# Later loads moved to the GpSimd DMA queue, the second block's load split, and semaphore reset moved to the end

A Trainium2 kernel in Tile, reviewed for correctness before it was run.

## The reference

~~~python
import numpy as np
def setup_inputs():
    batch, seq, dim = 32, 512, 1024
    return {
        "x": np.random.randn(batch, seq, dim).astype(np.float32),
    }
def reference(x: np.ndarray) -> np.ndarray:
    relu_x = np.maximum(x, 0)
    return np.sum(relu_x, axis=-1).astype(np.float32)
import numpy as _np_drawn
_drawn = setup_inputs
def setup_inputs():
    _np_drawn.random.seed(223192317)
    return _drawn()
~~~

## The kernel before

This version passed the check below.

~~~python
import concourse.bass as bass
import concourse.tile as tile
from concourse import mybir
F32 = mybir.dt.float32
RELU = mybir.ActivationFunctionType.Relu
MAX, ADD = mybir.AluOpType.max, mybir.AluOpType.add
P = 128
ROWS = 16
NBUF = 3
TWO = [[16], [16], [16], [8, 8], [8, 8], [7, 7], []]
ACT = [0, 0, 0, 0, 0, 2, 9]
DVE = [0, 0, 0, 0, 0, 0, 7]
TAIL = [8, 4]
START_PIECE, END_PIECE = 280, 260
PIECES = [240, 244]
EARLY = 1
SOFT = (2, 3, 4, 5)
def kernel_body(tc: tile.TileContext, x: bass.AP, out: bass.AP):
    nc = tc.nc
    sems = Semaphores(tc)
    tc.close()
    tc.compile()
    nc.cur_bb = nc.bb_map[tc.start_bb_name]
    body = nc.cur_bb.bb.instructions
    ends = list(body)
    body.clear()
    n_stores = relu_sum(nc, sems, x, out)
    body.extend(ends)
    nc.cur_bb = nc.bb_map[tc.start_bb_name + "_end"]
    nc.cur_bb.bb.instructions.clear()
    nc.sync.wait_ge(sems.pool, 1)
    nc.sync.sem_clear(span(sems.act, sems.dve, sems.pool, *sems.hard))
    nc.sync.wait_ge(sems.stored, 16 * n_stores).then_inc(sems.stored, -16 * n_stores)
    open_without_barrier(tc, EARLY)
def span(*sems):
    nums = sorted(s.num for s in sems)
    assert nums[-1] - nums[0] + 1 == len(nums)
    return range(nums[0], nums[-1] + 1)
class Semaphores:
    def __init__(self, tc: tile.TileContext):
        n = len(TWO) + len(TAIL) + 2 + len(PIECES)
        self.soft = [tc.alloc_semaphore(f"load{i}") for i in SOFT]
        self.hard = [tc.alloc_semaphore(f"load{i}") for i in range(n) if i not in SOFT]
        soft, hard = iter(self.soft), iter(self.hard)
        self.loads = [next(soft if i in SOFT else hard) for i in range(n)]
        self.pool = tc.alloc_semaphore("pool")
        self.act = tc.alloc_semaphore("act")
        self.dve = tc.alloc_semaphore("dve")
        self.stored = tc.alloc_semaphore("stored")
def relu_sum(nc, sems: Semaphores, x: bass.AP, out: bass.AP):
    x_flat = x.flatten_outer_dims()
    N, D = x_flat.shape
    NT = N // P
    NB = len(TWO)
    assert N == P * NT == P * ROWS * (NB + 1)
    assert sum(TAIL) == ROWS - 4 and START_PIECE + END_PIECE + sum(PIECES) == D
    bufs = [nc.alloc_sbuf_tensor(f"io{i}", [P, ROWS, D], F32) for i in range(NBUF)]
    res = nc.alloc_sbuf_tensor("res", [P, NT], F32)
    extra = len(PIECES) + 1
    parts = [
        nc.alloc_sbuf_tensor(f"piece{i}", [P, w + extra * (i + 1 == len(PIECES))], F32)
        for i, w in enumerate(PIECES)
    ]
    N1 = P * ROWS
    xf = x_flat[:N1].rearrange("(p m) d -> p m d", p=P)
    xv = x_flat[N1:].rearrange("(p m) d -> p m d", p=P)
    o_flat = out.rearrange("b s -> (b s)")
    of = o_flat[:N1].rearrange("(p m) -> p m", p=P)
    ov = o_flat[N1:].rearrange("(p m) -> p m", p=P)
    def rows(m, n):
        if m < ROWS:
            return xf[:, m : m + n, :]
        return xv[:, m - ROWS : m - ROWS + n, :]
    def sums(m, n):
        if m < ROWS:
            return of[:, m : m + n], res[:, m : m + n]
        return ov[:, m - ROWS : m - ROWS + n], res[:, m : m + n]
    n_load = n_act = n_dve = n_store = 0
    def load(dst, src, after=None):
        nonlocal n_load
        if n_load in SOFT:
            dma = nc.gpsimd.dma_start(out=dst, in_=src, single_packet=True)
        else:
            dma = nc.sync.dma_start(out=dst, in_=src)
        if after:
            dma.wait_op(sems.dve, after[1], "sem-ge")
        dma.then_inc(sems.loads[n_load], 16)
        n_load += 1
        return sems.loads[n_load - 1]
    def store(m, n, act, dve):
        nonlocal n_store
        dst, src = sums(m, n)
        nc.sync.wait_ge(sems.act, act)
        nc.sync.dma_start(out=dst, in_=src).wait_op(sems.dve, dve, "sem-ge").then_inc(
            sems.stored, 16
        )
        n_store += 1
    def clamp(ap, loaded):
        nonlocal n_act
        if n_act == 0:
            nc.scalar.preload_act_table(RELU).wait_op(loaded, 16, "sem-ge")
            loaded = None
        i = nc.scalar.activation(out=ap, in_=ap, func=RELU)
        if loaded is not None:
            i.wait_op(loaded, 16, "sem-ge")
        i.then_inc(sems.act, 1)
        n_act += 1
    def total(ap, m, n):
        nonlocal n_dve
        nc.vector.tensor_reduce(
            out=res[:, m : m + n], in_=ap, axis=mybir.AxisListType.X, op=ADD
        ).wait_op(sems.act, n_act, "sem-ge").then_inc(sems.dve, 1)
        n_dve += 1
    def act_row(ap, accum_out, loaded):
        nonlocal n_act
        i = nc.scalar.activation(out=ap, in_=ap, func=RELU, accum_out=accum_out)
        if loaded is not None:
            i.wait_op(loaded, 16, "sem-ge")
        i.then_inc(sems.act, 1)
        n_act += 1
    def dve_row(ap, accum_out, loaded):
        nonlocal n_dve
        i = nc.vector.tensor_scalar(
            out=ap,
            in0=ap,
            scalar1=0.0,
            scalar2=None,
            op0=MAX,
            op1=ADD,
            accum_out=accum_out,
        )
        if loaded is not None:
            i.wait_op(loaded, 16, "sem-ge")
        i.then_inc(sems.dve, 1)
        n_dve += 1
    freed = []
    m = 0
    for j in range(NB):
        buf = bufs[j % NBUF]
        loaded = load(buf[:, :, :], rows(m, ROWS), j >= NBUF and freed[j - NBUF])
        c = 0
        act_waits = dve_waits = loaded
        for n in TWO[j]:
            clamp(buf[:, c : c + n, :], act_waits)
            total(buf[:, c : c + n, :], m + c, n)
            act_waits = None
            c += n
        for _ in range(ACT[j]):
            act_row(buf[:, c, :], res[:, m + c : m + c + 1], act_waits)
            act_waits = None
            c += 1
        for _ in range(DVE[j]):
            dve_row(buf[:, c, :], res[:, m + c : m + c + 1], dve_waits)
            dve_waits = None
            c += 1
        assert c == ROWS
        freed.append((n_act, n_dve))
        m += ROWS
    nc.gpsimd.wait_ge(sems.act, freed[SOFT[-1]][0])
    nc.gpsimd.wait_ge(sems.dve, freed[SOFT[-1]][1])
    for j in SOFT:
        nc.gpsimd.wait_ge(sems.loads[j], 16)
    nc.gpsimd.dma_reset(span(*sems.soft))
    nc.gpsimd.sem_clear(span(*sems.soft))
    nc.gpsimd.sem_inc(sems.pool, 1)
    buf = bufs[NB % NBUF]
    c = 0
    for n in TAIL:
        loaded = load(
            buf[:, c : c + n, :], rows(m, n), None if c else freed[NB - NBUF]
        )
        for i in range(n):
            if i % 2 == 0 or (n == 8 and i == 7):
                act_row(buf[:, c, :], res[:, m : m + 1], loaded if i == 0 else None)
            else:
                dve_row(buf[:, c, :], res[:, m : m + 1], loaded if i == 1 else None)
            c += 1
            m += 1
    flat = buf[:, :, :].rearrange("p c d -> p (c d)")
    src = rows(m, 4).rearrange("p c d -> p (c d)")
    at = c * D
    split = 2 * D
    b = split + START_PIECE
    end = split + D - END_PIECE
    last, w = parts[-1], PIECES[-1]
    others = [last[:, w + i : w + i + 1] for i in range(extra)]
    loaded = load(flat[:, at : at + b], src[:, :b])
    act_row(buf[:, c, :], res[:, m : m + 1], loaded)
    sums_act = n_act
    dve_row(buf[:, c + 1, :], res[:, m + 1 : m + 2], loaded)
    sums_dve = n_dve
    dve_row(flat[:, at + split : at + b], others[0], None)
    loaded = load(flat[:, at + end : at + 4 * D], src[:, end:])
    act_row(buf[:, c + 3, :], res[:, m + 3 : m + 4], loaded)
    dve_row(flat[:, at + end : at + 3 * D], others[1], loaded)
    arrived = []
    for part, n in zip(parts, PIECES):
        arrived.append(load(part[:, :n], src[:, b : b + n]))
        b += n
    assert b == end
    store(0, ROWS, *freed[0])
    store(ROWS, NT - ROWS - 2, sums_act, sums_dve)
    for i in range(len(PIECES) - 1):
        dve_row(parts[i][:, :], others[2 + i], arrived[i])
    nc.vector.wait_ge(arrived[-1], 16)
    nc.vector.tensor_scalar(
        out=last[:, :],
        in0=last[:, :],
        scalar1=0.0,
        scalar2=None,
        op0=MAX,
        op1=ADD,
        accum_out=res[:, NT - 2 : NT - 1],
    ).wait_op(sems.dve, n_dve, "sem-ge").then_inc(sems.dve, 1)
    n_dve += 1
    store(NT - 2, 2, n_act, n_dve)
    return n_store
def open_without_barrier(tc: tile.TileContext, n_loads: int):
    SP = mybir.EngineType.SP
    blocks = tc.nc.main_func.blocks
    opening = blocks[0].instructions
    body = next(b for b in blocks if b.name == tc.start_bb_name).instructions
    for i in list(opening):
        if isinstance(i, (mybir.InstDrain, mybir.InstEventSemaphore)):
            opening.remove(i)
    loads = [i for i in body if i.engine == SP][:n_loads]
    for i in loads:
        assert isinstance(i, mybir.InstDMACopy)
        body.remove(i)
    at = next(n for n, i in enumerate(opening) if i.engine == SP)
    opening[at:at] = loads
_INS = ['x']
_OUTS = [((32, 512), 'float32')]
def kernel(**inputs):
    import numpy as _np
    import concourse.bacc as _bacc
    import concourse.tile as _tile
    from concourse import mybir as _mybir
    from concourse.bass_utils import run_bass_kernel_spmd as _run
    nc = _bacc.Bacc("TRN2", target_bir_lowering=False, num_devices=1)
    arrays, args = {}, []
    for name in _INS:
        a = _np.ascontiguousarray(inputs[name])
        if a.dtype.kind in "iu":
            a = a.astype(_np.int64)
        arrays[f"in_{name}_dram"] = a
        args.append(nc.dram_tensor(f"in_{name}_dram", a.shape, _mybir.dt.from_np(a.dtype), kind="ExternalInput").ap())
    for i, (shape, dtype) in enumerate(_OUTS):
        dt = _mybir.dt.from_np(_np.dtype(dtype))
        args.append(nc.dram_tensor(f"out_{i}_dram", shape, dt, kind="ExternalOutput").ap())
    with _tile.TileContext(nc) as tc:
        kernel_body(tc, *args)
    r = _run(nc, [arrays], core_ids=[0])
    got = tuple(r.results[0][f"out_{i}_dram"] for i in range(len(_OUTS)))
    return got[0]
~~~

## The change

The first block and a second block split into 14 and 2 rows stay on the sync queue, and every later load is issued from GpSimd as a single packet. GpSimd starts once the 14-row load has landed, so its first DMA follows the hardware-queue loads closely. Because GpSimd now carries the last pieces too, its DMA reset and semaphore clear move to the end of the program. There they should overlap the last vector instruction and the final store, and `pool` then lets sync clear the rest.

~~~diff
--- before.py
+++ after.py
@@ -13,9 +13,10 @@
 TAIL = [8, 4]
 START_PIECE, END_PIECE = 280, 260
 PIECES = [240, 244]
 EARLY = 1
-SOFT = (2, 3, 4, 5)
+SHARE = 2
+HARD = 3
 def kernel_body(tc: tile.TileContext, x: bass.AP, out: bass.AP):
     nc = tc.nc
     sems = Semaphores(tc)
     tc.close()
@@ -28,25 +29,24 @@
     body.extend(ends)
     nc.cur_bb = nc.bb_map[tc.start_bb_name + "_end"]
     nc.cur_bb.bb.instructions.clear()
     nc.sync.wait_ge(sems.pool, 1)
-    nc.sync.sem_clear(span(sems.act, sems.dve, sems.pool, *sems.hard))
+    nc.sync.sem_clear(span(*sems.hard))
+    nc.sync.sem_clear(span(sems.act, sems.dve, sems.pool))
     nc.sync.wait_ge(sems.stored, 16 * n_stores).then_inc(sems.stored, -16 * n_stores)
     open_without_barrier(tc, EARLY)
 def span(*sems):
     nums = sorted(s.num for s in sems)
     assert nums[-1] - nums[0] + 1 == len(nums)
     return range(nums[0], nums[-1] + 1)
 class Semaphores:
     def __init__(self, tc: tile.TileContext):
-        n = len(TWO) + len(TAIL) + 2 + len(PIECES)
-        self.soft = [tc.alloc_semaphore(f"load{i}") for i in SOFT]
-        self.hard = [tc.alloc_semaphore(f"load{i}") for i in range(n) if i not in SOFT]
-        soft, hard = iter(self.soft), iter(self.hard)
-        self.loads = [next(soft if i in SOFT else hard) for i in range(n)]
-        self.pool = tc.alloc_semaphore("pool")
+        n = len(TWO) + 1 + len(TAIL) + 2 + len(PIECES)
+        self.loads = [tc.alloc_semaphore(f"load{i}") for i in range(n)]
+        self.soft, self.hard = self.loads[HARD:], self.loads[:HARD]
         self.act = tc.alloc_semaphore("act")
         self.dve = tc.alloc_semaphore("dve")
+        self.pool = tc.alloc_semaphore("pool")
         self.stored = tc.alloc_semaphore("stored")
 def relu_sum(nc, sems: Semaphores, x: bass.AP, out: bass.AP):
     x_flat = x.flatten_outer_dims()
     N, D = x_flat.shape
@@ -77,9 +77,11 @@
         return ov[:, m - ROWS : m - ROWS + n], res[:, m : m + n]
     n_load = n_act = n_dve = n_store = 0
     def load(dst, src, after=None):
         nonlocal n_load
-        if n_load in SOFT:
+        if n_load >= HARD:
+            if n_load == HARD:
+                nc.gpsimd.wait_ge(sems.loads[1], 16)
             dma = nc.gpsimd.dma_start(out=dst, in_=src, single_packet=True)
         else:
             dma = nc.sync.dma_start(out=dst, in_=src)
         if after:
@@ -136,9 +138,15 @@
     freed = []
     m = 0
     for j in range(NB):
         buf = bufs[j % NBUF]
-        loaded = load(buf[:, :, :], rows(m, ROWS), j >= NBUF and freed[j - NBUF])
+        if j == 1:
+            n = ROWS - SHARE
+            first = load(buf[:, :n, :], rows(m, n))
+            loaded = load(buf[:, n:, :], rows(m + n, SHARE))
+            nc.scalar.wait_ge(first, 16)
+        else:
+            loaded = load(buf[:, :, :], rows(m, ROWS), j >= NBUF and freed[j - NBUF])
         c = 0
         act_waits = dve_waits = loaded
         for n in TWO[j]:
             clamp(buf[:, c : c + n, :], act_waits)
@@ -155,15 +163,8 @@
             c += 1
         assert c == ROWS
         freed.append((n_act, n_dve))
         m += ROWS
-    nc.gpsimd.wait_ge(sems.act, freed[SOFT[-1]][0])
-    nc.gpsimd.wait_ge(sems.dve, freed[SOFT[-1]][1])
-    for j in SOFT:
-        nc.gpsimd.wait_ge(sems.loads[j], 16)
-    nc.gpsimd.dma_reset(span(*sems.soft))
-    nc.gpsimd.sem_clear(span(*sems.soft))
-    nc.gpsimd.sem_inc(sems.pool, 1)
     buf = bufs[NB % NBUF]
     c = 0
     for n in TAIL:
         loaded = load(
@@ -213,8 +214,15 @@
         accum_out=res[:, NT - 2 : NT - 1],
     ).wait_op(sems.dve, n_dve, "sem-ge").then_inc(sems.dve, 1)
     n_dve += 1
     store(NT - 2, 2, n_act, n_dve)
+    nc.gpsimd.wait_ge(sems.act, n_act)
+    nc.gpsimd.wait_ge(sems.dve, n_dve - 1)
+    for sem in sems.loads[HARD:n_load]:
+        nc.gpsimd.wait_ge(sem, 16)
+    nc.gpsimd.dma_reset(span(*sems.soft))
+    nc.gpsimd.sem_clear(span(*sems.soft))
+    nc.gpsimd.sem_inc(sems.pool, 1)
     return n_store
 def open_without_barrier(tc: tile.TileContext, n_loads: int):
     SP = mybir.EngineType.SP
     blocks = tc.nc.main_func.blocks
~~~

## The check

The check is the build for the chip, then a run in the instruction-level simulator with its race detector on. The run must end, and the outputs must be finite and agree with the reference within bounds. The ways it can end:

A. it passes
B. a data race: two accesses to the same memory (SBUF, PSUM or DRAM) that nothing orders, a PSUM bank conflict among them
C. a semaphore race: a wait that different increments can meet, or an increment or clear that is not ordered with a wait and can change what the wait sees
D. deadlock or hang: instructions wait on each other for ever, whether the build finds the cycle, the simulator stops, or the run times out
E. NaN or inf turns up in an output or on the way
F. wrong values: finite, but they differ from the reference by more than the check allows
G. a read of memory that was never written or still holds another tile's data, or an access out of bounds
H. the build refuses the kernel: no space, an operand or instruction that the hardware rules do not allow, or a check of the builder such as low-precision accumulation
I. the chip stops the program with an error

## The review, before the run

**Load numbering.** The count is 7 + 1 + 2 + 2 + 2 = 14. Block 0 is load 0, block 1 is loads 1 and 2, and blocks 2 to 6 are loads 3 to 7. The tail is loads 8 and 9, the last four rows are loads 10 and 11, and the pieces are loads 12 and 13. With `HARD = 3`, GpSimd issues loads 3 to 13, so `sems.soft` holds 11 semaphores. Each semaphore serves one DMA, so no two transfers share a count. The early SP instruction is still load 0.

**Split block.** Rows 0..13 and 14..15 are disjoint and cover the buffer. `nc.scalar.wait_ge(first, 16)` precedes the clamp, which itself waits on load 2. The vector total waits on `act`. Safe.

**Buffer reuse.** Loads 4, 5, 6 and 7 wait for `dve` 1, 2, 3 and 5. Load 8 reuses `bufs[1]` and waits for `freed[4]`, which is `dve` 7. In blocks 0 to 4 each total waits for its clamp, so the `dve` count covers the ScalarE writes as well. Block 5's two ScalarE-only rows are in `bufs[2]`, which is never reloaded. Loads 9 to 11 follow load 8 on the same in-order issuer, and the piece buffers are fresh. Safe.

**Deadlock.** The GpSimd waits depend only on earlier loads and compute. The final waits come after all eleven DMAs have been issued. No cycle was found.

**Spans and shapes.** The allocation order is loads, `act`, `dve`, `pool`, so the three spans are contiguous if numbers are handed out consecutively, as the old spans already required. Source slices match destinations: 2328, 1284, 240 and 244 elements, with 244 going into a 247-wide tensor. The three partial sums fill the rest. The arithmetic is unchanged.

**Descriptor load.** More transfers use the software ring, but the largest shape already passed there with `single_packet=True`. A ring limit is a small risk.

**Sync's clears.** The last store waits for the full `n_dve` and `n_act`, and sync then waits for `pool`. GpSimd's wait on `loads[1]` precedes its `pool` increment. The clears of `hard`, `act`, `dve` and `pool` are therefore ordered after their waiters.

**GpSimd's clear, the least trusted place.** GpSimd clears loads 3 to 13, so every wait on those semaphores must be ordered before the clear. ScalarE's waits are covered by `wait_ge(sems.act, n_act)`. Vector's waits on loads 7 to 12 belong to instructions whose increments are covered by `nc.gpsimd.wait_ge(sems.dve, n_dve - 1)`.

Load 13 is different. Vector waits for it with `nc.vector.wait_ge(arrived[-1], 16)`, immediately before the final `tensor_scalar`. Only that final instruction's increment, which brings `dve` to `n_dve`, proves that the wait has passed. The count `n_dve - 1` comes from the row over `parts[0]`, which precedes the wait in program order.

Suppose `dve` is already at `n_dve - 1` when load 13 reaches 16. Vector and GpSimd then wait on the same semaphore for the same value. GpSimd may pass, run `dma_reset`, and execute `sem_clear(span(*sems.soft))`. No edge shows that Vector has already seen 16, and a Vector that looked late would find zero and stall for ever.

GpSimd's own wait on load 13 orders the clear after the DMA's increments, not after Vector's wait. The `pool` handshake comes later and does not help. The old version cleared the last piece's semaphore from sync, after a store that waited for all of `n_dve`, so it had the missing edge.

In simulated time Vector probably wakes before the reset and clear finish, so the values should be right and an actual hang is unlikely. A detector working from ordering edges should report the clear against the wait. The case for passing is that the detector might judge by simulated time only.

Chances: A 0.29, B 0.04, C 0.57, D 0.03, E 0.01, F 0.01, G 0.01, H 0.03, I 0.01.

Forecast: C

## The result

The version failed with a semaphore race.

~~~text
SemaphoreRace: Pool (I-178) clears semaphore 113:load13 from 16 to 0 and is not ordered after DVE (I-160)'s wait for it >= 16, which this update can make false again: on hardware the wait may pass before that, after it, or never.
~~~

## The repair

A later version passed the same check. Against the failing version:

~~~diff
--- before.py
+++ after.py
@@ -216,7 +216,7 @@
     n_dve += 1
     store(NT - 2, 2, n_act, n_dve)
     nc.gpsimd.wait_ge(sems.act, n_act)
-    nc.gpsimd.wait_ge(sems.dve, n_dve - 1)
+    nc.gpsimd.wait_ge(sems.dve, n_dve)
     for sem in sems.loads[HARD:n_load]:
         nc.gpsimd.wait_ge(sem, 16)
     nc.gpsimd.dma_reset(span(*sems.soft))
~~~

## Why

**Where the counts stand.** The new version issues loads 0 to 13, and `PIECES` uses loads 12 and 13. `arrived[-1]` is therefore the semaphore `load13` that the message names. With `HARD = 3`, `self.soft` is `self.loads[HARD:]`, so `load13` belongs to the range that GpSimd clears.

The `dve` increments add up as follows:

- Blocks 0 to 2 give 3, blocks 3 to 5 give 6, and block 6 gives 7, which makes 16.
- The tail gives 3 and 2, which makes 21.
- The last four rows give three more, which makes 24.
- The row over `parts[0]` brings `dve` to 25.
- The final `tensor_scalar` brings it to 26.

**The missing edge.** Vector's order at the end is the row over `parts[0]` (increment to 25), then `nc.vector.wait_ge(arrived[-1], 16)`, then the final `tensor_scalar` (increment to 26). The load wait is a separate instruction, and the `tensor_scalar` carries its own `wait_op(sems.dve, n_dve, "sem-ge")`.

The GpSimd block stands after the last `n_dve += 1`, so `n_dve` there is 26. The line `nc.gpsimd.wait_ge(sems.dve, n_dve - 1)` asks for 25. Reaching 25 proves that the `parts[0]` row is done and says nothing about the wait behind it.

GpSimd then waits for each soft load to reach 16, `load13` included. That orders the clear after the DMA's increments. It does not order it after Vector's observation of them.

Once `load13` is 16, `dve` is 25 and GpSimd's other waits are met, nothing orders Vector's wait against GpSimd's `sem_clear(span(*sems.soft))`. The clear takes `load13` from 16 to 0 and can make Vector's condition false again. This is what the tool reports: Pool's clear "is not ordered after DVE (I-160)'s wait for it >= 16".

The later handshake through `pool` does not help, because GpSimd raises `pool` after its own clear. The version before the change had the edge. There the last piece's semaphore was in `sems.hard`, and sync cleared it after a store that waits for the full `n_dve`.

**The repair.** Its only changed line replaces `n_dve - 1` with `n_dve`. GpSimd now waits for 26, which only the final `tensor_scalar` can supply. That instruction follows the load wait in Vector's own stream, so its increment cannot come before the wait has passed. The clear is then ordered after every wait that Vector makes on a soft semaphore.

This is a cure and not a way of silencing the check: it adds the missing dependency. Its price, by the code, is that GpSimd's reset and clear can no longer overlap the last vector instruction. They can still overlap the final store. No timing was printed.

**What does not fail by itself.** Issuing the last piece from GpSimd is what put `load13` into the range that GpSimd clears, but that alone is no fault. The 14 and 2 row split, the wait on `loads[1]` before the first GpSimd load, the eleven single-packet loads and the two separate clears on sync are all in the version that passes. The message names only `load13`, which agrees with the other soft waits being covered by `act` and by `dve` at 25.

**What the evidence does not settle.** The message does not say how wide the gap would be in real time. A different repair, such as moving `load13` into the group that sync clears, is not run.

## On a chip

It could do harm on a chip: if GpSimd clears `load13` before Vector has seen 16, Vector waits for a value that no later DMA supplies, and the kernel hangs. This rests on the code, on the tool's words "may pass before that, after it, or never", and on the Trainium skill's page "Trainium Architecture — The Big Picture", which says that engines run in parallel and synchronize only through semaphores. No chip run is shown, so how often it would happen is open.

## The review in hindsight

The review was right about the letter and the place. The step that decided it was listing every wait on the cleared semaphores and asking which increment proves that each has passed: "Only that final instruction's increment, which brings `dve` to `n_dve`, proves that the wait has passed." It also closed the tempting way out, that GpSimd waits on load 13 itself: "GpSimd's own wait on load 13 orders the clear after the DMA's increments, not after Vector's wait." The tool's message has the same clear, the same semaphore and the same waiter.

Its remark that in simulated time an actual hang is unlikely was a guess about timing. The forecast letter rested on ordering edges instead.

## What to carry to other kernels

When a semaphore clear is moved earlier or to another engine, list every wait on each cleared semaphore and find the increment that can only happen after that wait has passed. For a wait that another engine makes, the clear must be ordered after that increment, by the clearing engine's own wait or through other semaphores. Its own wait for the same value proves only that the value arrived, not that the other engine saw it. Treat a `- 1` on a completion count as a claim to check: name the instruction left out, and see whether a wait attached to it, or a standalone wait in front of it, is left uncovered.
